# A change to a kernel

A Trainium2 kernel in Tile. Each change is traced through the code before it is run; then its result is given, and at the end why.

## The inputs

From the reference program:

~~~python
D_MODEL = 1024
BATCH = 1
SEQ = 512
DEPTH = 1
EPS = 1e-6
A_HEAD_DIM = 64
A_HEADS_PER_GROUP = 4
A_GROUPS = ((128, 1), (512, 4), (2048, 16))
A_HEADS = A_HEADS_PER_GROUP * len(A_GROUPS)
A_WIDTH = A_HEADS * A_HEAD_DIM
A_OUT = A_HEADS_PER_GROUP * A_HEAD_DIM
A_ROT_DIM = A_HEAD_DIM // 4
A_ROPE_THETA = 500000.0
B_HEADS = 8
B_NOPE = 64
B_ROPE = 32
B_QK = B_NOPE + B_ROPE
B_V = 64
B_Q_RANK = 512
B_KV_RANK = 256
B_ROPE_THETA = 10000.0
B_BLOCK = 128
B_OUT = B_HEADS * B_V
D_FF = 4 * D_MODEL
IN_A = 3 * A_WIDTH
IN_B = B_Q_RANK + B_KV_RANK + B_ROPE
IN_G = 2 * D_MODEL
IN_TOTAL = IN_A + IN_B + IN_G
CHUNK = 64
Q_BLOCK = 128
NEG_BIG = -1e30
EXP_CLIP = 60.0
D_MIX = D_MODEL
N_MIXERS = 4
GROUP_W = D_MIX // N_MIXERS
S5_CH = 16
S5_GROUPS = GROUP_W // S5_CH
S5_STATE = 64
S5_DT_MIN = 1e-3
S5_DT_MAX = 1e-1
HG_HEADS = 4
HG_DH = GROUP_W // HG_HEADS
FOX_HEADS = 4
FOX_DH = GROUP_W // FOX_HEADS
ML_HEADS = 4
ML_DH = GROUP_W // ML_HEADS
ML_CONV = 4
F32 = jnp.float32
def setup_inputs(seed=0):
    out = dict(first_inputs(seed))
    for name, value in second_inputs(seed + 1).items():
        if name != "x":
            out[name + "_2"] = value
    return out
def setup_inputs(seed=0):
    import zlib
    import numpy as np
    out = dict(_drawn_inputs(seed))
    spreads = {}
    factors = {'b_gate': 7.981,
     's5_lambda_re_2': 64.0,
     's5_c_re_2': 2.726,
     'mix_gain_2': 5.301,
     'ln_mix_pre_2': 3.481,
     'ln_mix_post_2': 4.694,
     'ln_ffn_pre_2': 4.369,
     'ln_ffn_post_2': 22.994,
     's5_b_re_2': 2.791,
     's5_b_im_2': 2.947,
     's5_c_im_2': 5.696}
    for name, (base, spread) in spreads.items():
        noise = np.random.default_rng([zlib.crc32(name.encode()), seed]).standard_normal(out[name].shape)
        drawn = base * np.exp(spread * noise) if base else spread * noise
        out[name] = jnp.asarray(drawn.astype(out[name].dtype))
    for name, factor in factors.items():
        out[name] = (out[name] * factor).astype(out[name].dtype)
    return out
~~~

## The kernel

This version passes the check below. Parts that the changes do not touch are left out, as marked.

~~~python
import math
from contextlib import ExitStack, contextmanager
import numpy as np
import concourse.bass as bass
import concourse.tile as tile
from concourse import mybir
from concourse._compat import with_exitstack
F32 = mybir.dt.float32
F32R = mybir.dt.float32r
BF16 = mybir.dt.bfloat16
U32 = mybir.dt.uint32
I32 = mybir.dt.int32
AF = mybir.ActivationFunctionType
OP = mybir.AluOpType
AX = mybir.AxisListType
D = 1024
T = 512
# ... lines 18 to 26 stand in the diff
    u = {}
    qkv = {"q": 0, "k": 768, "v": 1536}
    def rows(k0, n):
        return [128 * (k0 + i) for i in range(n)]
# ... lines 31 to 57 left out
    def grouped(nm, w, sizes):
        for g, n in enumerate(sizes):
            k0 = sum(sizes[:g])
            if g in SEVEN.get(nm, ()):
# ... lines 62 to 65 left out
            elif g + 1 < len(sizes):
# ... lines 67 to 73 left out
    grouped("ff2", "w_ff2", FF1)
    for nm, c0 in (("s5u", 0), ("hq", 256), ("hf", 512), ("fq", 1280), ("fk", 1536), ("mq", 2052), ("mk", 2308)):
        for m in range(2):
            u[nm, m] = ("w_in_2", rows(0, 8), list(range(c0 + 128 * m, c0 + 128 * m + 128)))
    for nm, c0 in (("hi", 768), ("hg", 1024), ("fv", 1792), ("mv", 2564), ("mo", 2820)):
# ... lines 79 to 87 left out
    grouped("down", "w_ffn_down_2", FF2)
    return u
UNITS = _units()
# ... lines 91 to 96 left out
PV = {}
# ... lines 98 to 104 left out
GV = ("norm_mix_post", "norm_mlp_post", "ln_mix_post_2", "ln_ffn_post_2")
# ... lines 106 to 187 left out
def program(ctx: ExitStack, tc: tile.TileContext, A, out):
    nc = tc.nc
    PE, ACT, DVE, POOL = nc.tensor, nc.scalar, nc.vector, nc.gpsimd
# ... lines 191 to 193 left out
    cp = ctx.enter_context(tc.tile_pool(name="cst", bufs=1))
    wpool = ctx.enter_context(tc.tile_pool(name="w", bufs=1))
    gpool = ctx.enter_context(tc.tile_pool(name="glob", bufs=1))
    psum = ctx.enter_context(tc.tile_pool(name="ps", bufs=1, space=bass.MemoryType.PSUM))
    dram = ctx.enter_context(tc.tile_pool(name="scr", bufs=1, space=bass.MemoryType.DRAM))
# ... lines 199 to 201 left out
    def phase(name, **bufs):
        with ExitStack() as st:
            CTX.bufs = bufs
            for a, n in (("cp", "c"), ("sp", "s"), ("up", "u")):
                setattr(CTX, a, st.enter_context(tc.tile_pool(name=f"{n}_{name}", bufs=1, reuse_waits="tile")))
            yield
    def u(nm="u", dt=F32, tag="u"):
        if tag in GLOBAL:
            return gpool.tile([128, 512], dt, name=nm, tag=tag, bufs=GLOBAL[tag])
        return CTX.up.tile([128, 512], dt, name=nm, tag=tag, bufs=CTX.bufs[tag])
    def acc():
        return psum.tile([128, 512], F32, name="acc", tag="acc", bufs=4)
# ... lines 214 to 217 left out
    def small(n, nm="s", bufs=8, p=128):
        return CTX.sp.tile([p, n], F32, name=nm, tag=f"s{nm}", bufs=bufs)
    pv = cp.tile([128, NPV], F32, name="pv")
# ... lines 221 to 223 left out
    cst = cp.tile([128, nr], F32, name="cstt")
# ... lines 225 to 228 left out
    identb = cp.tile([128, 128], BF16, name="identb")
    def pvc(k, i=0, n=1):
        o, _ = PV[k]
        return pv[:, o + i:o + i + n]
    def wload(keys, pieces=1, between=None, eng=DVE):
        tiles = []
        for key in keys:
            _, r, c = UNITS[key]
            n = len(r) * len(c)
            new = lambda nm, dt, bufs: wpool.tile([128, 1024], dt, name=nm, tag=nm, bufs=bufs)[:, 0:n]
            tiles.append((new("wraw", F32, WB[0]), new("whi", F32R, WB[1]), new("wlo", F32R, WB[1]),
                          UOFF[key], n, len(r)))
# ... lines 241 to 257 left out
    def wtile(keys, eng=DVE):
        return ktiles([wload([key], eng=eng)[0] for key in keys])
    def wrows(nm, n, eng=DVE):
        return ktiles([wload([(nm, h)], eng=eng)[0] for h in range(len(TMK[n]))], 0, n)
    def mm3(ps, w, x, first, last):
        PE.matmul(ps, lhsT=w[0], rhs=x[0], start=first, stop=False)
        PE.matmul(ps, lhsT=w[0], rhs=x[1], start=False, stop=False)
        PE.matmul(ps, lhsT=w[1], rhs=x[0], start=False, stop=last)
# ... lines 266 to 278 left out
    def lin(ps, w, xs, ts=ALL, ks=None):
# ... lines 280 to 282 left out
    def lin_fm(xs, keys, eng=DVE):
        ps = acc()
# ... lines 285 to 307 left out
    def layer(ms, keys, xs, sink, first=0, carry=None):
        n = len(xs)
        head, body = ms[:first], ms[first:]
        mm = lambda ps, w, k, ts: lambda: mm3(ps, w[k], (xs[k][0][:, ts], xs[k][1][:, ts]), k == 0, k == n - 1)
        if head:
            before, pre = carry
            A, B = head[:(len(head) + 1) // 2], head[(len(head) + 1) // 2:]
            half = lambda i: (ops if i in spare else acc)()[:, 0:256]
            spare = (3, 4, 8, 9)
            with in_order(mybir.EngineType.PE):
                ps, ws = {}, {}
                def run(ms, h, hooks):
                    for m in ms:
                        if m not in ws:
                            ws[m] = wtile(keys(m))
                        ps[m, h] = half(len(ps))
                    woven([mm(ps[m, h], ws[m], k, HALF[h]) for k in range(n) for m in ms], hooks)
                def sinks(ms, h):
                    for m in ms:
                        sink(m, ps[m, h], HALF[h])
                def rows(h, *ms):
                    if pre.R:
                        pre.spread(h)
                        for a in ms:
                            sinks(a, h)
                hooks = {1 + 4 * b: [f] for b, f in enumerate(pre.turns(before, 1))}
                run(A, 0, {})
                if not pre.R:
                    sinks(A, 0)
                run(B, 0, {7: [lambda: rows(0, A)], **hooks})
                sinks(B, 0)
                run(B, 1, {8: [lambda: rows(1)]})
                if not pre.R:
                    sinks(B, 1)
                run(A, 1, {})
                sinks(head if pre.R else A, 1)
        for m in body:
            sink(m, lin_fm(xs, keys(m)), ALL)
# ... lines 346 to 348 left out
    def output(nm, xs, post, nxt, ahead=None, late=None):
# ... lines 350 to 367 left out
    class Fill:
        def __init__(self, lag=1):
            self.plan, self.later = [], [None] * lag
# ... lines 371 to 389 left out
    class SumSq:
        def __init__(self):
            self.t, self.seen, self.extra = None, set(), {}
        def add(self, src, ts=ALL, eng=None, keep=False):
            if self.t is None:
                self.t = gpool.tile([128, 512], F32, name="ss", tag="ss", bufs=2)
            n = (ts.start, ts.stop)
            if n == (0, T):
                if not self.seen:
                    self.seen = {(h.start, h.stop) for h in HALF}
                    ACT.activation(self.t, src, AF.Square)
                else:
                    for h in HALF:
                        self.add(src[:, h], h, eng)
            elif n not in self.seen:
                self.seen.add(n)
                ACT.activation(self.t[:, ts], src, AF.Square)
            else:
                s = gpool.tile([128, 256], F32, name="sq", tag="sq", bufs=2)
                ACT.activation(s, src, AF.Square)
                if keep:
                    self.extra.setdefault(ts.start, []).append(s)
                else:
                    (eng or DVE).tensor_tensor(self.t[:, ts], self.t[:, ts], s, op=OP.add)
# ... lines 414 to 430 left out
        for _ in steps:
# ... lines 432 to 462 left out
        ps = mps()
# ... lines 464 to 467 left out
    class Post:
        def __init__(self, gk, old, new, tag):
            self.gk, self.old, self.new, self.tag = gk, old, new, tag
            self.ys = [[u("y", tag="h") for _ in range(2)] for _ in range(4)]
            small_ = lambda nm, n: cp.tile([128, n], F32, name=nm, tag=nm, bufs=2)
            self.ms, self.r = small_("mspost", 8), small_("rpost", 4)
            self.pre = None
            self.hs = {}
            self.p = {}
# ... lines 477 to 491 left out
        def seven(self, g, i, j, ps):
            if g == 0 and j == 0:
                if i in (2, 6):
                    t = gpool.tile([128, D], F32, name="hr", tag="hr", bufs=2)
                    ts = [t[:, 0:512], t[:, 512:1024]]
                elif i == 7:
                    ts = [u("p7", tag="g") for _ in range(2)]
                else:
                    r, f = {1: (0, 0), 3: (0, 1), 4: (2, 0), 5: (2, 1)}[i]
                    ts = [self.ys[r + t][f] for t in range(2)]
                self.p[i] = ts
            s = self.p[i][j]
            if g == 0:
                ACT.copy(s, ps)
            else:
                DVE.tensor_tensor(s, ps, s, op=OP.add)
# ... lines 508 to 517 left out
        def sink(self, j, f, ps, part=False):
# ... lines 519 to 524 left out
        def load(self, j):
            self.hs[j] = gpool.tile([128, D], F32, name="hr", tag="hr", bufs=2)
            nc.sync.dma_start(out=self.hs[j], in_=self.old[128 * j:128 * j + 128])
# ... lines 528 to 544 left out
        ACT.activation(junk, src, AF.Square, scale=D ** -0.5, accum_out=dst)
# ... lines 546 to 550 left out
    class Pre:
        def __init__(self, gk):
            self.gk = gk
            self.xs = [(u("xh", F32R, tag="xs"), u("xl", F32R, tag="xs")) for _ in range(KD)]
            self.ms = cp.tile([128, 8], F32, name="mspre", tag="mspre", bufs=2)
            self.r = cp.tile([128, 4], F32, name=f"r_{gk}")
            self.R = None
        def turns(self, post, h):
            def piece(b):
                tp = mps()
# ... lines 561 to 591 left out
        eng.tensor_tensor(X, t1, t2, op=OP.add)
    def tokpick(j):
        return lambda a: a[:, 128 * j:128 * j + 128]
    def mix1(new):
# ... lines 596 to 601 left out
        xs = []
# ... lines 603 to 667 left out
        po = Post("norm_mix_post", A["xt"], new, "u")
# ... lines 669 to 671 left out
    def mixers1(xs, zs, r_tm, rho, RX, rp, maskb):
# ... lines 673 to 690 left out
        def proj_v(g):
            n = 288 if g == 0 else 256
            us = wrows(f"Av{g}", n)
            for j in range(4):
# ... lines 695 to 704 left out
                if g == 0:
# ... lines 706 to 708 left out
                    def turn(kp=kp, j=j):
                        tp = mps()
# ... lines 711 to 715 left out
        def proj_qk(g):
# ... lines 717 to 720 left out
            for j in range(4):
# ... lines 722 to 726 left out
                def turn(j=j, t=t):
                    tp = mps().rearrange("p (a x) -> p a x", a=4)
# ... lines 729 to 750 left out
        def proj_qr():
            us = ktiles([wunit("uqr")], 0, 256)
            for j in range(4):
# ... lines 754 to 759 left out
                tv = t.rearrange("p (h d) -> p h d", h=8)
                for hs in (slice(0, 4), slice(4, 8)):
                    rope(tv[:, hs], rp("ropeB", j, 64), 32, DVE)
                def turn(j=j, t=t):
                    tp = mps()
# ... lines 765 to 798 left out
        class ItemA:
            def __init__(self, g, j0, e):
                self.g, self.j0, self.e = g, j0, e
                self.step = 2 if g else 1
                self.js = range(j0, j0 + self.step)
                self.nb = len(self.blocks(j0))
                self.W = sum(x[1] for x in self.blocks(j0))
# ... lines 806 to 813 left out
            def products(self):
                g, j0, W, step = self.g, self.j0, self.W, self.step
# ... lines 816 to 825 left out
                for jj, j in enumerate(self.js):
                    k0 = self.blocks(j)[0][0]
                    for a in range(2):
                        PE.matmul(Sv[:, jj, a], lhsT=QKV[g]["q"][a][rr, 128 * j:128 * j + 128],
                                  rhs=QKV[g]["k"][a][rr, k0:k0 + W], start=False,
                                  stop=(jj == step - 1 and a == 1))
                        yield
            def scores(self, other):
                for _ in zip(self.products(), other.products()):
# ... lines 835 to 837 left out
            def softmax(self):
                g, j0, e, W, step, Sv = self.g, self.j0, self.e, self.W, self.step, self.Sv
                Pv = self.view(self.P, 1)[:, :, :, 0, 0:W]
                s = stv[g]
                nm = s[:, j0:j0 + step, e:4:2]
# ... lines 843 to 852 left out
            def turn(self):
                tp, self.PT = mps(), u("PT")
                Pv = self.view(self.P, 1)
                tpv, PTv = (self.view(x, self.nb) for x in (tp, self.PT))
                for jj, j in enumerate(self.js):
                    for a in range(2):
                        for b, (c0, w, _) in enumerate(self.blocks(j)):
                            o = c0 - self.blocks(j)[0][0]
                            PE.transpose(tpv[0:w, jj, a, b], Pv[:, jj, a, 0, o:o + w], ident)
                cpy = DVE.tensor_copy if self.e == 0 else ACT.copy
                if self.W == 128 * self.nb:
                    cpy(self.PT, tp)
                else:
                    for b, (c0, w, _) in enumerate(self.blocks(self.j0)):
                        cpy(PTv[0:w, 0, :, b], tpv[0:w, 0, :, b])
            def out(self):
# ... lines 869 to 871 left out
                po = pos[g, jp].rearrange("p (j h d) -> p j h d", j=2, h=4)
                PTv = self.view(self.PT, self.nb)
                for jj, j in enumerate(self.js):
                    for a in range(2):
                        h = 2 * a + e
                        for b, (c0, w, v) in enumerate(self.blocks(j)):
                            PE.matmul(po[:, j % 2, h], lhsT=PTv[0:w, jj, a, b],
                                      rhs=QKV[g]["v"][v][0:w, 64 * h:64 * h + 64], start=(b == 0),
                                      stop=(b == self.nb - 1))
                if e and self.js[-1] % 2:
                    (ACT.copy if jp else DVE.tensor_copy)(OG[g, jp], pos[g, jp])
        def weights_a():
# ... lines 884 to 894 left out
            for g in range(3):
                DVE.tensor_tensor(w[:, :, g], M, sv[:, :, g, 0:4], op=OP.subtract)
# ... lines 897 to 903 left out
            for (g, jp), o in OG.items():
                x = 4 * (g > 0) + 2 * jp
                ov = o.rearrange("p (j h d) -> p j h d", j=2, h=4)
                POOL.tensor_tensor(ov, ov, w[:, x:x + 2, g, :, None].to_broadcast([128, 2, 4, 64]), op=OP.mult)
# ... lines 908 to 918 left out
        zero = CTX.cp.tile([128, 1], BF16, name="zero")
        POOL.memset(zero, 0.0)
        class ItemB:
            def __init__(self, p, i, e):
                self.p, self.i, self.e = p, i, e
# ... lines 924 to 938 left out
            def turn(self):
                tp, self.PT = mps(), u("PT")
                for kt in range(4):
                    PE.transpose(tp[:, 128 * kt:128 * kt + 128], self.P[:, 128 * kt:128 * kt + 128], ident)
                (ACT.copy if self.e else DVE.tensor_copy)(self.PT, tp)
            def out(self):
# ... lines 945 to 951 left out
                po = pos["b", p]
                for kt in range(4):
                    for f, PT in enumerate((last_pt[0], self.PT)):
                        h = 2 * p + f
                        PE.matmul(po[64 * f:64 * f + 64, 128 * i:128 * i + 128],
                                  lhsT=VB[kt][:, 64 * h:64 * h + 64], rhs=PT[:, 128 * kt:128 * kt + 128],
                                  start=False, stop=(i == 3 and kt == 3))
                if i == 3:
                    OB.append(split(po, nm="ob", tag="h"))
        hb = CTX.cp.tile([128, 16], F32, name="hb")
        DVE.tensor_scalar(hb, pvc("b_gate", 0, 16), 0.5, None, op0=OP.mult)
        gates = {}
        def gate(m, tag):
# ... lines 965 to 970 left out
            ACT.activation(gt, gt, AF.Tanh, scale=0.5, bias=hb[:, m:m + 1])
# ... lines 972 to 1019 left out
    class Pairs:
        def __init__(self, nm, sizes):
            self.a, self.n, self.first, self.ops, m = {}, {}, {}, {}, 0
            self.mark = None
            self.of = {}
            for g, n in enumerate(sizes):
                if g in SEVEN[nm]:
                    self.of.update({m + i: (g, i // 2) for i in range(n)})
                m += n
        def add(self, m, a, ts):
            if m not in self.of:
                return False
            p = self.of[m]
            self.a.setdefault(p, {})[m] = a
            self.n[p] = self.n.get(p, 0) + ts.stop - ts.start
            if self.n[p] == 2 * T:
                a = self.a.pop(p)
                self.pair(p, *(a[m] for m in sorted(a)))
            return True
        def pair(self, p, a, b):
            t0, t1 = HALF
            x, y = u("sx"), u("sy")
            POOL.tensor_tensor(x[:, t0], a[:, t1], b[:, t1], op=OP.add)
            POOL.tensor_tensor(x[:, t1], x[:, t0], a[:, t0], op=OP.subtract)
            POOL.tensor_tensor(y[:, t0], a[:, t0], a[:, t1], op=OP.subtract)
            POOL.tensor_tensor(y[:, t1], b[:, t0], x[:, t1], op=OP.subtract)
            if p[1] == 0:
                self.first[p[0]] = u("a0h", F32R, tag="g"), u("a0l", F32R, tag="g")
            a0 = tuple(t[:, HALF[p[1]]] for t in self.first[p[0]])
            ACT.copy(a0[0], a[:, t0])
            DVE.tensor_tensor(a0[1], a[:, t0], a0[0].bitcast(F32), op=OP.subtract)
            bs, xs, ys = (split(t, tag="g", nm="pr") for t in (b, x, y))
            half = lambda s, t: tuple(v[:, t] for v in s)
# ... lines 1053 to 1059 stand in the diff
            o = UOFF[(nm, g), r, f]
            with tc.issue_after(pairs.mark):
                nc.sync.dma_start(out=W[r, f], in_=A["wp"][o:o + 128 * 1024].rearrange("(p n) -> p n", p=128))
        A0, B0, B1, t = W[0, 0], W[1, 0], W[1, 1], W[0, 1]
        def parts(raw):
            hi, lo = (wpool.tile([128, 1024], F32R, name=n, tag=n, bufs=WB[1]) for n in ("whi", "wlo"))
            ACT.copy(hi, raw)
            DVE.tensor_tensor(lo, raw, hi.bitcast(F32), op=OP.subtract)
            return [(hi[:, 512 * i:512 * i + 512], lo[:, 512 * i:512 * i + 512]) for i in range(2)]
# ... lines 1069 to 1080 stand in the diff
        for i, w in weights():
            for j in range(2):
                ps = ops() if i == 7 else acc()
                for k in range(2):
                    xh, xl = pairs.ops[g, k][i]
# ... lines 1086 to 1107 stand in the diff
                continue
            hs = [hid[m] for m in ms]
            if g + 1 < len(sizes):
                for f in range(2):
                    ws = ktiles([wload([((nm, g), f, i)])[0] for i in range(n // 2)], 0, 512)
                    for j in range(4):
                        ps = acc()
                        woven(by_token(ps, hs, ws, j, range(n), n), {})
                        post.part(g, j, f, ps)
            else:
                post.gains()
                wk = [wload([((nm, g), k)])[0] for k in range(n)]
                ws = [ktiles(wk, 512 * f, 512) for f in range(2)]
                with in_order(mybir.EngineType.PE):
                    for j in range(4):
                        pss = acc(), acc()
                        steps = [by_token(pss[f], hs, ws[f], j, range(n), n) for f in range(2)]
                        if nxt is None and j == 3:
                            woven(steps[0], {})
                            post.sink(j, 0, pss[0], True)
                            woven(steps[1], {})
                            post.sink(j, 1, pss[1], True)
                        else:
                            turn = {3 + b: [t] for b, t in enumerate(nxt.turns(post, 0))} if j == 3 else {}
                            woven([st for pair in zip(*steps) for st in pair], turn)
                            for f in range(2):
                                post.sink(j, f, pss[f], True)
                        post.done(j, nxt)
            n0 += n
# ... lines 1137 to 1147 stand in the diff
            ACT.activation(hi, a, AF.Square)
            POOL.tensor_tensor(a, a, a, op=OP.mult)
            DVE.tensor_tensor(lo, a, hi.bitcast(F32), op=OP.subtract)
        def stats():
            DVE.tensor_scalar(r2, both(pre.ms, slice(0, 4)), EPS, None, op0=OP.add)
            DVE.reciprocal(r2, r2)
            po.scaled(r2)
# ... lines 1155 to 1164 stand in the diff
        eng.tensor_tensor(t[1], ai, bi, op=OP.mult)
        eng.tensor_tensor(re, t[0], t[1], op=OP.subtract)
        eng.tensor_tensor(t[0], ar, bi, op=OP.mult)
# ... lines 1168 to 1173 stand in the diff
            nc.scalar.dma_start(out=p2, in_=A["p2"][:, 0:n5])
            def pc(k):
                o, n = P2OFF[k]
                return p2[:, o:o + n]
            sc = CTX.cp.tile([128, 32, 8], F32, name="s5s")
            ix = iter(range(32))
            self.nx = nx = lambda: sc[:, next(ix), :]
            lr, dt, mag, ang, w0, w1 = (nx() for _ in range(6))
# ... lines 1182 to 1192 left out
            for q, dst in ((0.25, uph[0]), (0.0, uph[1])):
                DVE.tensor_scalar(w0, ang, 1.0 / (2 * math.pi), q, op0=OP.mult, op1=OP.add)
                DVE.tensor_scalar(w0, w0, MAGIC, None, op0=OP.add)
                DVE.tensor_scalar(w0, w0, MAGIC, None, op0=OP.subtract)
# ... lines 1197 to 1202 left out
            self.pw = pw = [None] + [(nx(), nx()) for _ in range(4)]
# ... lines 1204 to 1224 left out
            DVE.tensor_tensor(w0, w0, w1, op=OP.subtract)
            DVE.tensor_tensor(cf[1], w0, den, op=OP.mult)
            self.b3 = lambda a, hb=None: (a if hb is None else a[:, 4 * hb:4 * hb + 4])[:, :, None].to_broadcast(
                [128, 8 if hb is None else 4, 16])
            v3 = lambda a: a.rearrange("p (b q) -> p b q", q=16)
            tmp = u("s5t", tag="s5")
            self.tq = [v3(tmp[:, 64 * i:64 * i + 64]) for i in range(4)]
            tb = u("s5b", tag="s5")
# ... lines 1233 to 1236 left out
            self.VM, self.CP = [[None] * 2, [None] * 2], [[None] * 2, [None] * 2]
            self.TM, self.RH = [None] * 2, [None] * 2
            self.CT = [[None] * 2, [None] * 2]
        def maps(self, hb):
# ... lines 1241 to 1247 stand in the diff
            def pad(dst, i, src, neg=False):
                d = dst.rearrange("p (b i e q) -> p b i e q", b=4, i=4, e=2)
                for e in range(2):
                    r = slice(64 * e, 64 * e + 64)
                    POOL.tensor_scalar(d[r, :, i, e, :], src[r], -1.0 if neg else 1.0, 0.0, op0=OP.mult, op1=OP.add)
            bb = [b[:, h4] for b in self.bb]
            cc = [c[:, h4] for c in self.cc]
            for i in range(4):
                if i == 3:
                    re, im = bb
                else:
                    re, im = tq[2:4]
                    cmul(re, im, b3(pw[3 - i][0], hb), b3(pw[3 - i][1], hb), *bb, tq[0:2])
# ... lines 1261 to 1264 left out
            for i in range(4):
                re, im = tq[2:4]
                cmul(re, im, b3(pw[i + 1][0], hb), b3(pw[i + 1][1], hb), *cc, tq[0:2])
# ... lines 1268 to 1281 stand in the diff
                o = kp_[0:32, 128 * b:128 * b + 128]
                for c in range(2):
                    PE.matmul(o[:, 0:32], lhsT=bl[c], rhs=C0[:, 128 * b + 32 * c:128 * b + 32 * c + 32],
                              start=(c == 0), stop=(c == 1))
                for c in range(2):
                    PE.matmul(o[:, 32:128], lhsT=bl[c], rhs=CP[c][:, 128 * b:128 * b + 96],
                              start=(c == 0), stop=(c == 1))
            ks = u("ks", tag="s5")
            kv = ks[0:32].rearrange("p (b x) -> p b x", b=4)
            DVE.tensor_copy(ks[0:32], kp_[0:32])
            dd = CTX.sp.tile([32, 128], F32, name="s5d", tag="s5d", bufs=1).rearrange("p (b x) -> p b x", b=4)
            od, _ = P2OFF["d"]
# ... lines 1294 to 1315 stand in the diff
                n = 1 << s_
                for hb in range(2):
                    src = [f(self.CT[c][hb])[:, :, 0:n] for c in range(2)]
                    dst = [f(self.CT[c][hb])[:, :, n:2 * n] for c in range(2)]
                    pb = [cur[c][:, 4 * hb:4 * hb + 4, None].to_broadcast([128, 4, n]) for c in range(2)]
                    cmul(*dst, *src, *pb, [f(t)[:, :, 0:n] for t in ts])
# ... lines 1322 to 1327 stand in the diff
        nc.gpsimd.dma_start(out=p2, in_=A["p2"][:, o2:ow])
        nc.gpsimd.dma_start(out=wglu, in_=A["p2"][:, ow:ow + 512])
        causal = CTX.cp.tile([128, 128], BF16, name="causal")
# ... lines 1331 to 1334 left out
        for n in (64, 128, 256):
            again[n] = CTX.cp.tile([128, T], F32, name=f"again{n}")
            POOL.memset(again[n], 1.0)
            POOL.memset(again[n][:, 0:T:n], 0.0)
# ... lines 1339 to 1341 left out
        pre = carry[1]
        pre.rows()
        xs, rt, RX = pre.xs, pre.r, pre.R
        first = {}
        def first_sink(key, ps, ts):
            if key not in first:
                first[key] = u(key[0])
            o, r = first[key][:, ts], RX[:, ts]
            if key[0] == "s5u":
                i4 = lambda a: a.rearrange("p (c i) -> p i c", i=4)
                c = slice(ts.start // 4, ts.stop // 4)
                o, ps, r = first[key].rearrange("p (i c) -> p i c", i=4)[:, :, c], i4(ps), i4(r)
            DVE.tensor_tensor(o, ps, r, op=OP.mult)
        layer([(nm, m) for nm in ("s5u", "hf", "hq") for m in range(2)], lambda key: [key], xs, first_sink,
              first=HEAD, carry=carry)
        rh = CTX.cp.tile([128, 4], F32, name="rh2")
        DVE.tensor_scalar(rh, rt, 0.5, None, op0=OP.mult)
        with in_order(mybir.EngineType.PE):
            Y, NC, ahead = mixers2(xs, rt, rh, RX, first, s5, p2, pc, wglu, causal, hm, again)
        po, nxt = Post("ln_mix_post_2", old, new, "u"), Pre("ln_ffn_pre_2")
        output("out2", Y, po, nxt, ahead, lambda: NC.end(1))
        return po, nxt
    def mixers2(xs, rt, rh, RX, first, s5, p2, pc, wglu, causal, hm, again):
        def fm(nm, m, sink, eng=DVE):
            w, ps = wtile([(nm, m)], eng), acc()
# ... lines 1367 to 1369 left out
            sink(m, ps)
            yield
        def tm(nm, sink, n=256, eng=DVE):
            us = wrows(nm, n, eng)
            for j in range(4):
                ps = acc()
                lin_tm(ps[:, 0:n], xs, tokpick(j), us, 0, n)
                sink(j, ps)
# ... lines 1378 to 1384 left out
        def two(nm, tag="u"):
# ... lines 1386 to 1393 left out
        for mt in range(2):
            UB.append(u("ub", tag="h"))
            sd = dram.tile([128, 512], F32, name="sd", tag="sd", bufs=2)
# ... lines 1397 to 1399 left out
        def s5_in(hb):
            v = []
            for c in range(2):
                ps = ops()
                for b in range(4):
                    PE.matmul(ps[:, 128 * b:128 * b + 128], lhsT=s5.VM[c][hb][:, 128 * b:128 * b + 128],
                              rhs=UB[hb][:, 128 * b:128 * b + 128], start=True, stop=True)
                v.append(ps)
            C, S = s5.CT[0][hb], s5.CT[1][hb]
            t = [u("s5w", tag="h") for _ in range(4)]
# ... lines 1410 to 1413 left out
            POOL.tensor_tensor(t[0], t[0], t[1], op=OP.add)
            POOL.tensor_tensor(t[2], t[2], t[3], op=OP.subtract)
            DVE.tensor_tensor_scan(t[1], s5.RH[hb], t[0], 0.0, op0=OP.mult, op1=OP.add)
            DVE.tensor_tensor_scan(t[3], s5.RH[hb], t[2], 0.0, op0=OP.mult, op1=OP.add)
# ... lines 1418 to 1421 left out
            X = [u("s5x") for _ in range(2)]
            for x in X:
                POOL.memset(f4(x)[:, :, 0:1], 0.0)
            POOL.tensor_tensor(f4(X[0])[:, :, 1:128], f4(t[0])[:, :, 0:127], f4(t[2])[:, :, 0:127], op=OP.subtract)
            POOL.tensor_tensor(f4(X[1])[:, :, 1:128], f4(t[1])[:, :, 0:127], f4(t[3])[:, :, 0:127], op=OP.add)
            return X
        gf = []
        def s5_out(hb, X):
            ps = ops()
            for b in range(4):
                c_ = slice(128 * b, 128 * b + 128)
                PE.matmul(ps[:, c_], lhsT=s5.TM[hb][:, c_], rhs=UB[hb][:, c_], start=True, stop=False)
                PE.matmul(ps[:, c_], lhsT=s5.CP[0][hb][:, c_], rhs=X[0][:, c_], start=False, stop=False)
                PE.matmul(ps[:, c_], lhsT=s5.CP[1][hb][:, c_], rhs=X[1][:, c_], start=False, stop=True)
            g = u("gfi", tag="h")
            ACT.activation(g, ps, AF.Gelu_apprx_tanh)
            sd = dram.tile([128, 512], F32, name="sg", tag="sg", bufs=2)
# ... lines 1439 to 1441 left out
            nc.sync.dma_start(out=gf[hb], in_=sd)
# ... lines 1443 to 1458 left out
        def s5_end(r):
            RA = spread(r)
            hg_ = CTX.cp.tile([128, 2], F32, name="hgain")
            DVE.tensor_scalar(hg_, pvc("mix_gain_2", 0, 2), 0.5, None, op0=OP.mult)
            YA = []
            for m in range(2):
# ... lines 1465 to 1469 left out
                DVE.scalar_tensor_tensor(v(lo), y, g, v(hi).bitcast(F32), op0=OP.mult, op1=OP.subtract)
                YA.append((hi, lo))
            return YA
        def lower_bounds():
            lbt = CTX.cp.tile([128, 6], F32, name="lbt")
            lg = pvc("hgrn_lb_logits_2", 0, 2)
            DVE.tensor_tensor(lbt[:, 0:2], lg, lg, op=OP.subtract)
# ... lines 1477 to 1479 left out
            DVE.tensor_tensor(lbt[:, 2:4], lbt[:, 0:2], lbt[:, 0:2], op=OP.subtract)
# ... lines 1481 to 1485 left out
        def decay(m):
# ... lines 1487 to 1494 left out
            POOL.tensor_tensor(w, w, l1, op=OP.subtract)
# ... lines 1496 to 1501 left out
        def hscan(m, seg):
            b = u("hb")
            DVE.tensor_tensor_scan(b, again[seg], hf[m], 0.0, op0=OP.mult, op1=OP.add)
            return b
        def coarse(m):
# ... lines 1507 to 1509 left out
            for L in (256, 128, 64):
# ... lines 1511 to 1517 left out
                POOL.tensor_tensor(e4[:, :, 0], b4[:, :, 0], end[:, :, None].to_broadcast([128, n, L]),
                                   op=OP.subtract)
# ... lines 1520 to 1524 left out
        G = CTX.cp.tile([128, 4, 12], F32, name="G")
        _, HV = two("hv", "g")
# ... lines 1527 to 1529 left out
        LS2 = CTX.cp.tile([128, 4, 12], F32, name="LS2")
        CB = CTX.cp.tile([128, 4, 8], F32, name="CB")
        EM = CTX.cp.tile([128, 4, 4], F32, name="EM")
        def gates_log():
            LS = CTX.cp.tile([128, 4, 12], F32, name="LS")
# ... lines 1535 to 1537 left out
            return DVE.scalar_tensor_tensor(LS2, G, 0.0, LS, op0=OP.min, op1=OP.subtract)
# ... lines 1539 to 1580 left out
        def conv(half, lst):
            def sink(m, ps):
# ... lines 1583 to 1606 left out
        def fox_sink(nm):
            r1, r2, sg, sc = {"fq": (64, 96, 1.0, 0.125), "fk": (96, 64, -1.0, 1.0)}[nm]
            def sink(m, ps):
# ... lines 1610 to 1721 left out
        class Headnorm:
            def __init__(self, O, mul, extra, gi, nm):
                self.O, self.mul, self.extra, self.gi = O, mul, extra, gi
                self.res = [(u(nm + "h", F32R), u(nm + "l", F32R)) for _ in range(2)]
            def part(self, i):
                O = self.O[i]
# ... lines 1728 to 1740 left out
            def end(self, i):
                tp = mps()
# ... lines 1743 to 1775 left out
        def d_out(h, ST, po):
            for j in range(4):
                c0 = 130 * (j % 2) + 65 * (h % 2)
                for i in range(j + 1):
                    PE.matmul(po[j // 2][:, c0:c0 + 65], lhsT=ST[h, i][:, 128 * (j - i):128 * (j - i) + 128],
                              rhs=MV[i][:, h, :], start=(i == 0), stop=(i == j))
        def d_end(m, po, MO):
            for jb in range(2):
                pv_ = po[jb][:, 0:260].rearrange("p (j h d) -> p j h d", j=2, h=2)
# ... lines 1785 to 1803 left out
        def c_turn(i, h, P, PT):
            n = 128 * i + 128
            tp = mps()
            for kt in range(i + 1):
                PE.transpose(tp[:, 128 * kt:128 * kt + 128], P[i, h][:, 128 * kt:128 * kt + 128], ident)
            PT[i, h] = u("PT", tag="g")
            (ACT.copy if h % 2 else DVE.tensor_copy)(PT[i, h][:, 0:n], tp[:, 0:n])
        def c_out(i, h, PT, po):
            if h == 0:
                po[i] = ops()
            for kt in range(i + 1):
                PE.matmul(po[i][:, 64 * h:64 * h + 64], lhsT=PT[i, h][:, 128 * kt:128 * kt + 128],
                          rhs=FV[kt][:, 64 * h:64 * h + 64], start=(kt == 0), stop=(kt == i))
        def c_end(i, po, fl, FOj):
            DVE.reciprocal(fl[i], fl[i])
            DVE.tensor_tensor(FOj[i].rearrange("p (h d) -> p h d", h=4),
                              po[i][:, 0:256].rearrange("p (h d) -> p h d", h=4),
                              fl[i][:, :, None].to_broadcast([128, 4, 64]), op=OP.mult)
        plan.extend([tm("hi", hi_sink, 268), tm("mv", mv_sink), tm("fv", fv_sink)])
        plan.append(tm("hg", hg_sink))
        plan.extend([fm("mq", m, conv(0, mq)) for m in range(2)] + [fm("mk", m, conv(1, mk)) for m in range(2)])
        plan.extend([fm("fq", m, fox_sink("fq")) for m in range(2)] + [fm("fk", m, fox_sink("fk")) for m in range(2)])
        plan.append(tm("mo", mo_sink))
# ... lines 1827 to 1861 left out
        po = [ops(), ops()]
        reg = lambda j, h: po[j // 2][:, 256 * (j % 2) + 64 * h:256 * (j % 2) + 64 * h + 64]
# ... lines 1864 to 1884 left out
        HO, _ = two("ho", "h")
        for i in range(2):
# ... lines 1887 to 1893 left out
            (ACT.copy if i else DVE.tensor_copy)(HO[i], po[i])
        NB = Headnorm(HO, lambda o, i: DVE.tensor_tensor(o, o, SGt[i], op=OP.mult), rh, 2, "yb")
        YA = s5_end(r)
        fill(1)
        MO, _ = two("mo")
        ST, dpo = {}, {}
        half = CTX.cp.tile([128, 4], F32, name="half")
        POOL.memset(half, 0.5)
# ... lines 1902 to 1965 left out
    def ffn2(carry, old, new):
        pre = carry[1]
        pre.rows()
        R = pre.R
        hid, sil = {}, {}
        def sink(key, ps, ts):
            nm, m = key
# ... lines 1973 to 1981 left out
            if pairs.add(m, sil[m], ts):
                return
            if m not in hid:
                hid[m] = u("hidh", F32R, tag="g"), u("hidl", F32R, tag="g")
            hi, lo = (t[:, ts] for t in hid[m])
            ACT.copy(hi, a)
            DVE.tensor_tensor(lo, a, hi.bitcast(F32), op=OP.subtract)
        po, pairs = Post("ln_ffn_post_2", old, new, "u"), Pairs("down", FF2)
        groups(FF2, lambda m: [("gate", m), ("up", m)], pre.xs, sink, carry, "down", hid, po, None,
               [lambda: po.scaled(pre.r)], pairs)
    hd = [dram.tile([T, D], F32, name=f"hd{i}") for i in range(3)]
# ... lines 1993 to 1999 stand in the diff
    with phase("f2", u=8):
        ffn2(carry, hd[2], out)
def kernel(**inputs):
    import concourse.bacc as bacc
    from concourse.bass_utils import run_bass_kernel_spmd
    arrays = pack(inputs)
    nc = bacc.Bacc("TRN2", target_bir_lowering=False, num_devices=1)
# ... lines 2007 to 2014 left out
~~~

## The check

Each version is built for the chip and then run in the instruction-level simulator with its race detector on. The run must end, and the outputs must be finite and agree with the reference within bounds. A version can fail by a data race, a semaphore race, a deadlock, NaN or inf, wrong values, a read of memory that it has not written, or a refusal by the build. The simulator fills memory that was never written with NaN and refuses most reads of bytes that still belong to an earlier tile. Tile gives a tile its slot at its first write; tiles of one tag take their slots in the order in which the code first writes them, while other ready work may be reordered; a deadlock over slots is found when the kernel is built. The race detector takes semaphore waits and drains, with what follows from them, as order. Queue order serves between TensorE's matmuls and transposes, except in the row-tile case below; on another engine it does not order a compute instruction's write after an earlier compute instruction's read, whatever the distance. It also counts as data races, when nothing orders them, two engines on one PSUM bank and 32-partition quadrant, reads included; two matmuls from different row tiles of one tiling mode into one bank and quadrant; and two Pool instructions in which different Q7 cores both read or both write the same 16 partitions, the cores being counted from each operand's start partition. A wait on an engine's compute instruction covers its earlier compute instructions. Most reads of SBUF or PSUM bytes last written under another tensor's name are refused, padding included.

## Change 1, to the kernel above

~~~diff
--- before.py
+++ after.py
@@ -18,9 +18,9 @@
 KD = D // 128
 EPS = 1e-6
 NEG = -1e30
-FF1 = (6, 6, 6, 6, 4, 4)
+FF1 = (4,) * 8
 FF2 = (4, 4, 4, 4, 2, 4)
-SEVEN = {"down": range(4)}
+SEVEN = {"ff2": range(7), "down": range(4)}
 TMK = {256: ((0, 4), (4, 4)), 268: ((0, 3), (3, 3), (6, 2)), 288: ((0, 3), (3, 3), (6, 2)),
        384: ((0, 2), (2, 2)), 512: ((0, 2),)}
 def _units():
@@ -1053,7 +1053,7 @@
             self.ops[p] = {1: a0, 2: half(bs, t0), 4: half(bs, t1), 5: half(xs, t0), 6: half(xs, t1),
                            7: half(ys, t0), 3: half(ys, t1)}
             self.mark = self.mark or last(mybir.EngineType.Activation)
-    def seven(nm, g, pairs, post):
+    def seven(nm, g, pairs, post, eng):
         W = {}
         for r, f in ((0, 0), (1, 0), (1, 1), (0, 1)):
             W[r, f] = CTX.up.tile([128, 1024], F32, name="wq", tag="wq", bufs=4)
@@ -1069,12 +1069,12 @@
         def weights():
             yield 1, parts(A0)
             yield 2, parts(B0)
-            POOL.tensor_tensor(t, B1, t, op=OP.subtract)
+            eng.tensor_tensor(t, B1, t, op=OP.subtract)
             yield 7, parts(t)
-            POOL.tensor_tensor(t, t, A0, op=OP.add)
+            eng.tensor_tensor(t, t, A0, op=OP.add)
             yield 6, parts(t)
-            POOL.tensor_tensor(B0, B0, t, op=OP.subtract)
-            POOL.tensor_tensor(t, B1, t, op=OP.subtract)
+            eng.tensor_tensor(B0, B0, t, op=OP.subtract)
+            eng.tensor_tensor(t, B1, t, op=OP.subtract)
             yield 4, parts(B0)
             yield 5, parts(t)
             yield 3, parts(B1)
@@ -1086,22 +1086,23 @@
                     c = slice(128 * j, 128 * j + 128)
                     mm3(ps, (xh[:, c], xl[:, c]), w[k], k == 0, k == 1)
                 post.seven(g, i, j, ps)
-    def groups(sizes, tiles, xs, sink, carry, nm, hid, post, nxt, between=(), pairs=None):
+    def groups(sizes, tiles, xs, sink, carry, nm, hid, post, nxt, between=(), pairs=None,
+               eng=POOL):
         n0 = 0
         lead = 0
         for g, n in enumerate(sizes):
             ms = list(range(n0, n0 + n))
             todo = [x for m in ms[lead:] for x in tiles(m)]
+            lead = 1 if g + 1 < len(sizes) else 0
+            todo += [x for m in range(n0 + n, n0 + n + lead) for x in tiles(m)]
             layer(todo, lambda key: [key], xs, sink, first=0 if g else HEAD, carry=carry)
-            lead = 1 if g + 1 < len(sizes) else 0
-            layer([x for m in range(n0 + n, n0 + n + lead) for x in tiles(m)], lambda key: [key], xs, sink)
             if g < len(between):
                 with ExitStack() as st:
                     for e in (mybir.EngineType.Pool, mybir.EngineType.DVE, mybir.EngineType.Activation):
                         st.enter_context(tc.issue_after(last(e)))
                     between[g]()
             if g in SEVEN.get(nm, ()):
-                seven(nm, g, pairs, post)
+                seven(nm, g, pairs, post, eng)
                 if g + 1 not in SEVEN[nm]:
                     post.joined()
                 n0 += n
@@ -1137,11 +1138,19 @@
     def ffn1(carry, old, new, s5):
         r2 = cp.tile([128, 4], F32, name="r2f")
         pre = carry[1]
-        hid = {}
+        hid, rel = {}, {}
         def sink(key, ps, ts):
             m = key[1]
+            if m in pairs.of:
+                if m not in rel:
+                    rel[m] = u("relu")
+                a = rel[m][:, ts]
+                ACT.activation(a, ps, AF.Relu)
+                ACT.activation(a, a, AF.Square)
+                pairs.add(m, rel[m], ts)
+                return
             if m not in hid:
-                hid[m] = u("hidh", F32R, tag="hid"), u("hidl", F32R, tag="hid")
+                hid[m] = u("hidh", F32R, tag="g"), u("hidl", F32R, tag="g")
             hi, lo = (t[:, ts] for t in hid[m])
             a = u("relu")[:, ts]
             ACT.activation(a, ps, AF.Relu)
@@ -1155,10 +1164,11 @@
             s5.scalars()
         maps = [s5.maps(hb) for hb in range(2)]
         step = lambda *ms: lambda: [next(m, None) for m in ms]
-        po = Post("norm_mlp_post", old, new, "hid")
+        po, pairs = Post("norm_mlp_post", old, new, "u"), Pairs("ff2", FF1)
         nxt = Pre("ln_mix_pre_2")
         groups(FF1, lambda m: [("ff1", m)], pre.xs, sink, carry, "ff2", hid, po, nxt,
-               [lambda: (stats(), step(maps[0])()), step(*maps), step(maps[1]), s5.tables])
+               [stats, step(maps[0]), step(maps[0]), step(maps[1]), step(maps[1]), s5.tables, lambda: None, s5.load],
+               pairs, DVE)
         return po, nxt
     def cmul(re, im, ar, ai, br, bi, t, eng=POOL):
         eng.tensor_tensor(t[0], ar, br, op=OP.mult)
@@ -1168,6 +1178,27 @@
         eng.tensor_tensor(t[1], ai, br, op=OP.mult)
         eng.tensor_tensor(im, t[0], t[1], op=OP.add)
     class S5:
+        def __init__(self):
+            self.kept = {}
+        def keep(self, nm, c, hb, t):
+            d = self.kept[nm, c, hb] = dram.tile([128, 512], F32, name=f"k{nm}{c}{hb}")
+            nc.sync.dma_start(out=d, in_=t)
+        def load(self):
+            for hb in range(2):
+                for nm, to in (("vm", self.VM), ("ct", self.CT), ("rh", self.RH)):
+                    for c in range(2 if nm != "rh" else 1):
+                        self.back(nm, c, hb, to)
+            for hb in range(2):
+                for nm, to in (("tm", self.TM), ("cp", self.CP)):
+                    for c in range(2 if nm != "tm" else 1):
+                        self.back(nm, c, hb, to)
+        def back(self, nm, c, hb, to):
+            t = u(nm, tag="g")
+            nc.sync.dma_start(out=t, in_=self.kept[nm, c, hb])
+            if nm in ("rh", "tm"):
+                to[hb] = t
+            else:
+                to[c][hb] = t
         def scalars(self):
             n5 = P2OFF["gb"][0]
             self.p2 = p2 = CTX.cp.tile([128, n5], F32, name="p2")
@@ -1241,7 +1272,7 @@
             pw, tq, b3 = self.pw, self.tq, self.b3
             h4 = slice(4 * hb, 4 * hb + 4)
             VP = [u("vp", tag="s5") for _ in range(2)]
-            CP = [u("cp", tag="g") for _ in range(2)]
+            CP = [u("cp", tag="s5") for _ in range(2)]
             C0 = u("c0", tag="s5")
             for t in VP + CP + [C0]:
                 POOL.memset(t, 0.0)
@@ -1268,14 +1299,15 @@
                 pad(CP[0], i, re)
                 pad(CP[1], i, im, neg=True)
             for c in range(2):
-                self.CP[c][hb] = CP[c]
+                self.keep("cp", c, hb, CP[c])
             yield
             for c in range(2):
                 tp = mps()
                 for b in range(4):
                     PE.transpose(tp[:, 128 * b:128 * b + 128], VP[c][:, 128 * b:128 * b + 128], ident)
-                self.VM[c][hb] = u("vm", tag="g")
-                (ACT.copy if c else DVE.tensor_copy)(self.VM[c][hb], tp)
+                vm = u("vm", tag="s5")
+                (ACT.copy if c else DVE.tensor_copy)(vm, tp)
+                self.keep("vm", c, hb, vm)
             kp_ = mps()
             for b in range(4):
                 bl = [VP[c][:, 128 * b + 96:128 * b + 128] for c in range(2)]
@@ -1294,22 +1326,24 @@
             DVE.tensor_tensor(dd, ident[0:32, None, 0:32].to_broadcast([32, 4, 32]),
                               self.p2[0:32, od + 4 * hb:od + 4 * hb + 4, None].to_broadcast([32, 4, 32]), op=OP.mult)
             DVE.tensor_tensor(kv[:, :, 0:32], kv[:, :, 0:32], dd, op=OP.add)
-            self.TM[hb] = u("tmx", tag="g")
-            POOL.memset(self.TM[hb], 0.0)
-            tv = self.TM[hb].rearrange("p (b x) -> p b x", b=4)
+            tm = u("tmx", tag="s5")
+            POOL.memset(tm, 0.0)
+            tv = tm.rearrange("p (b x) -> p b x", b=4)
             for i in range(4):
                 (ACT.copy if i % 2 else DVE.tensor_copy)(tv[32 * i:32 * i + 32, :, 32 * i:128],
                                                          kv[:, :, 0:128 - 32 * i])
+            self.keep("tm", 0, hb, tm)
         def tables(self):
             f = lambda t: t.rearrange("p (b c) -> p b c", b=4)
             cur = self.ph[1]
             for hb in range(2):
-                self.RH[hb] = u("rh", tag="g")
+                self.RH[hb] = u("rh", tag="s5")
                 for c in range(2):
-                    self.CT[c][hb] = u("ct", tag="g")
+                    self.CT[c][hb] = u("ct", tag="s5")
                     POOL.memset(f(self.CT[c][hb])[:, :, 0:1], 1.0 - c)
                 DVE.tensor_copy(f(self.RH[hb]), self.rho4[:, 4 * hb:4 * hb + 4, None].to_broadcast([128, 4, 128]))
                 POOL.memset(f(self.RH[hb])[:, :, 0:1], 0.0)
+                self.keep("rh", 0, hb, self.RH[hb])
             other = (self.nx(), self.nx())
             ts = [u("s5u", tag="s5") for _ in range(2)]
             for s_ in range(7):
@@ -1322,6 +1356,9 @@
                 if s_ < 6:
                     cmul(*other, *cur, *cur, self.scr2, DVE)
                     cur, other = other, cur
+            for hb in range(2):
+                for c in range(2):
+                    self.keep("ct", c, hb, self.CT[c][hb])
     def mix2(carry, old, new, s5):
         o2, ow = P2OFF["gb"][0], P2OFF["wglu"][0]
         p2, wglu = CTX.cp.tile([128, ow - o2], F32, name="p2b"), u("wglu")
@@ -1993,7 +2030,7 @@
     with phase("m1", u=11, z=12):
         carry = mix1(hd[0])
     s5 = S5()
-    with phase("f1", u=3, hid=14, s5=6):
+    with phase("f1", u=6, s5=10, wq=4):
         carry = ffn1(carry, hd[0], hd[1], s5)
     with phase("m2", u=20):
         carry = mix2(carry, hd[1], hd[2], s5)
~~~

### Trace

1. Hunks in order.
 - FF1 becomes eight groups of 4, and SEVEN gains "ff2" for groups 0 to 6.
 - `seven` takes `eng` for its weight sums.
 - `groups` moves the lead unit of the next group into the same `layer` call as `todo`.
 - The ffn1 `sink` gains a paired branch with `rel[m] = u("relu")` (tag "u"); `hid` moves to tag "g".
 - `Post` gets "u", `Pairs("ff2", FF1)` is built, and the `between` list is re-timed.
 - S5 gains `keep`, `load` and `back` through DRAM tiles. CP, vm, tmx, rh and ct move from tag "g" to tag "s5".
 - Phase f1 becomes u=6, s5=10, wq=4 (was u=3, hid=14, s5=6).

2. FF1 and units. The old sum 6+6+6+6+4+4 is 32; the new 8 × 4 is 32. 32 × 128 = 4096 = D_FF. `Pairs.of` maps m = 0..27 to (g, i // 2), and 28..31 stay unpaired. `grouped("ff2", "w_ff2", FF1)` reads the same SEVEN, so packing and use agree on shape; the body of that branch is left out. Indices agree.

3. `eng=DVE` in `seven`. The operands are four `wq` tiles, SBUF fp32 `[128, 1024]`. `eng.tensor_tensor(t, B1, t, op=OP.subtract)` is in place at equal addresses, both inputs start at partition 0, and fp32 `tensor_tensor` has no 2-port mode by the Trainium skill's VectorE page. Legal. ffn2 keeps the default POOL.

4. Algebra of the new sink. Relu and then Square are written into `rel[m][:, ts]`, and `pairs.add` receives the whole tile and `ts`. `self.n[p]` rises by 512 per unit, or by two halves of 256, and fires at `2 * T` = 1024. So a pair runs only when both units have both halves. The per-token scale still goes through `stats` and `po.scaled(r2)`, as before. Values look right.

5. DRAM names. `name=f"k{nm}{c}{hb}"` gives kvm00, kvm10, krh00 and so on, 16 distinct names: vm 4, ct 4, rh 2, tm 2, cp 4. `load` reads vm 2×2, ct 2×2, rh 2, tm 2, cp 2×2: the same 16. Each is kept by `between[5]` at the latest, and `s5.load` is entry 7. Every read has an earlier whole-tile write under that name.

6. Tag "s5", 10 slots. s5t and s5b are held. `maps(0)` takes VP 2, CP 2 and C0, making 7. After the yield vm 2 makes 9 and ks 10; tmx is the eleventh. By then VP, CP and C0 have had their last reads in the `kp_` matmuls and the `keep` DMAs, none of which needs tmx, so a slot comes free. `maps(1)` starts only at entry 3. `tables` takes RH 2, CT 4 and s5u 2, which is 8. It fits on the printed lines; `scalars` has parts left out.

7. Tag "g". One group's pairs take a0 2 plus 2 × 6 = 14, p7 takes 2, and the lead of group 7 takes 2 for `hid`. ffn2 makes the same demand at its group 3 to 4 boundary. `s5.load` asks for 16 after the 8 `hid` tiles. If GLOBAL["g"] is below 24, some of those loads follow the last group's matmuls, which need nothing from the loads. GLOBAL is left out; no cycle shows here.

8. Tag "u", 6 slots: does group 0 fit? For g = 0, `lead` is 0, so `todo` = units 0..3. Then `lead = 1` and `todo +=` unit 4, so five units go into `layer(..., first=HEAD)`. HEAD's value is left out. However, `half = lambda i: (ops if i in spare else acc)()` is called with `len(ps)`, and `spare = (3, 4, 8, 9)`. Indices 8 and 9 arise only with ten half outputs, that is, a head of at least 5. So `head = ms[:first]` very probably takes all five: A = units 0, 1, 2 and B = units 3, 4.

9. The head by hand. `run(A, 0)` and its sinks write the first halves of rel[0], rel[1], rel[2]. `run(B, 0)` writes those of rel[3], rel[4]. Five "u" slots are held. `sinks(B, 1)` completes units 3 and 4: pair (0,1) still lacks unit 2's second half, and pair (1,0) lacks unit 5. Neither fires.
 In `sinks(A, 1)`, unit 0 completes and then unit 1, and `pair((0,0), rel[0], rel[1])` runs. If `pre.R` is set, `sinks(head, 1)` goes through units 0 and 1 first, with the same five tiles held.

10. Inside that pair: `x, y = u("sx"), u("sy")`. The first write of x takes slot 6, and the first write of y, `POOL.tensor_tensor(y[:, t0], a[:, t0], a[:, t1], op=OP.subtract)`, needs a seventh. Can any of the six be freed first?
 - rel[0] is read by that very instruction.
 - rel[1] is read later by `y[:, t1], b[:, t0], x[:, t1]`.
 - x is read by that same line and by its split.
 - rel[2] and rel[3] are released only after pair (0,1), whose own sx and sy are first written after this sy in tag "u".
 - rel[4] waits for unit 5 in group 1, whose rel tile also comes later in the tag.
 No release precedes sy, so the wait is circular.

11. Could reordering break the cycle? Tiles of one tag are first written in code order, so pair (0,1)'s scratch and rel[5] cannot overtake sy. The tag is not shared with the S5 work, which uses "s5". ffn2 avoids this: its u=8 meets a head of five gate/up tiles spanning only units 0 to 2. With the lead in a separate call the head would be four units: 4 + sx + sy = 6, exactly u=6. The merged `todo` adds the one tile too many.

12. Later groups: `todo` is three units plus a lead (none in the last group) in full width. rel[4] and rel[5], sx and sy make 4, then rel[6], rel[7] and so on follow as tiles are released. No new trouble there.

13. Weighing. The indexing, the DRAM round trip and tag "s5" close; tag "g" shows no cycle. Tag "u" needs 7 of 6 slots in the first head, provided HEAD is at least 5, which `spare` implies. A HEAD of 4 would fit exactly and is the remaining doubt. The forecast is that the build finds a slot deadlock at the first `sy` of group 0 in ffn1.

Verdict before the run: it deadlocks (chance of passing: 17 in 100).

### Result

The version deadlocked.

~~~text
DeadlockException: Deadlock detected!
Tile wraw_4988 (needed by I-4991, InstDMACopy from kernel.py::244) is waiting for a slot of tag 'wraw' (without tag= or offset=, a tile's tag is its name) of pool 'w' (bufs=3); all of that tag's slots are held by wraw_4844, wraw_4900, wraw_4934.
Tile sy_4561 (needed by I-4564, InstTensorTensor from kernel.py::1044) is waiting for a slot of tag 'u' of pool 'u_f1' (bufs=6); all of that tag's slots are held by relu_4306, relu_4309, relu_4312, relu_4421, relu_4424, sx_4560.
Tile acc_4787 (needed by I-4788, InstMatmult from kernel.py::263) is waiting for a slot of tag 'acc' (without tag= or offset=, a tile's tag is its name) of pool 'ps' (bufs=4); all of that tag's slots are held by acc_4719, acc_4728, acc_4764, acc_4773.
Tile whi_4823 (needed by I-4825, InstTensorCopy from kernel.py::1066) is waiting for a slot of tag 'whi' (without tag= or offset=, a tile's tag is its name) of pool 'w' (bufs=5); all of that tag's slots are held by whi_4715, whi_4737, whi_4760, whi_4783, whi_4803.
Tile wq_5119 (needed by I-5120, InstDMACopy from kernel.py::1062) is waiting for a slot of tag 'wq' (without tag= or offset=, a tile's tag is its name) of pool 'u_f1' (bufs=4); all of that tag's slots are held by wq_4691, wq_5113, wq_5115, wq_5117.
If the tiles on a line above must be live at the same time, raise bufs= for their tag or give some of them another tag.
  line 2047, in kernel: with tile.TileContext(nc, schedule_with_timeline_sim=True) as tc:
~~~

## Trying a fix

Steps 8 to 10 found this fault: relu_4306, 4309, 4312, 4421, 4424 are rel[0] to rel[4], sx_4560 is the sixth holder, and sy_4561 is step 10's seventh. Tag "u" needs 7 slots; "s5" can give one up.

~~~diff
--- before.py
+++ after.py
@@ -2031,5 +2031,5 @@
         carry = mix1(hd[0])
     s5 = S5()
-    with phase("f1", u=6, s5=10, wq=4):
+    with phase("f1", u=7, s5=9, wq=4):
         carry = ffn1(carry, hd[0], hd[1], s5)
     with phase("m2", u=20):
~~~

Five rel tiles, sx and sy fill seven slots; pair (0,0) then frees four for pair (0,1). Nine "s5" slots hold s5t, s5b, VP, CP, C0 and vm; ks can wait, because the kp_ matmuls before it free others. The tables free RH before s5u is needed. The space total is unchanged. Remaining risks are a hidden cycle in tag "g", left-out S5 lines and the final numbers, so passing is more likely than not. Chance of passing: 72 in 100.

The patched version passed the check.

The run confirms that seven "u" slots and nine "s5" slots order without a deadlock and that every other part of the check passes; the patched version was not run on a chip. The patch cures the fault and keeps every part of the change. It gives up the tenth "s5" slot, so `ks` may wait. That nine would serve the left-out lines of `scalars` was inferred before the run, and the pass bears it out; no run changed either number alone.

## Why change 1 failed

The deciding rule is Tile's: tiles of one tag are first written in code order. The first pair's scratch must therefore get its slots while its own inputs are live and the tiles that wait for later pairs are held too. Before the change, ffn1's sink sent nothing to `pairs.add`: its `u("relu")` tile was spent within the sink, so a merged head would have held none of them for a later partner.

On a chip. The build stops while the instructions are being ordered, so no program exists and nothing reaches a chip.

The trace in hindsight. The forecast was right, by the real cause. Step 10 decided it. Step 8 rested on HEAD, which is left out, and inferred at least 5 from `spare = (3, 4, 8, 9)`; the first run bears that out.

Step 11's account of ffn2, "a head of five gate/up tiles spanning only units 0 to 2", rested on the same inference and on left-out sink lines. No message settles it, though ffn2 passed as it stands. Step 6 counted ten slots for tag "s5"; the patched version ran with nine, since `ks` can wait for the `kp_` matmuls to release older tiles. Step 7 left GLOBAL open. The pass shows that its slots for tag "g" suffice, but not how many there are.

To carry over. When a change moves one more unit into an interleaved head, count the tiles of each tag alive when the first consumer runs, including the scratch that consumer takes from the same tag. A tag whose scratch must be written before any older tile is released needs slots for both.
